# Trunk kernel: tensor-engine warm-up, two-stage weight prefetch, and moving the embedding transposes and the pooling projection in program order

A Trainium2 kernel in Tile, reviewed for correctness before it was run.

## The reference

~~~python
import jax
import jax.numpy as jnp
from jax import lax
import numpy as np
D_MODEL = 2048
BATCH = 1
SEQ = 256
DEPTH = 2
PLE_DIM = 256
D_FF = 4 * D_MODEL
N_EVEN = (DEPTH + 1) // 2
N_ODD = DEPTH // 2
NORM_EPS = 1e-6
POOL_WINDOWS = (2, 4, 8, 16)
POOL_GROUP = D_MODEL // 16
POOL_WIDTH = POOL_GROUP * len(POOL_WINDOWS)
GLA_HEADS = 4
GLA_WIDTH = D_MODEL - POOL_WIDTH
GLA_DV = GLA_WIDTH // GLA_HEADS
GLA_DK = GLA_DV // 2
GLA_QK = GLA_HEADS * GLA_DK
GLA_GATE_RANK = 16
GLA_TAU = 16.0
GLA_CHUNK = 64
EVEN_SPLITS = (POOL_WIDTH, POOL_WIDTH + GLA_QK, POOL_WIDTH + 2 * GLA_QK,
               POOL_WIDTH + 2 * GLA_QK + GLA_WIDTH, POOL_WIDTH + 2 * GLA_QK + 2 * GLA_WIDTH)
EVEN_IN = POOL_WIDTH + 2 * GLA_QK + 2 * GLA_WIDTH + GLA_GATE_RANK
EVEN_MIX = POOL_WIDTH + GLA_WIDTH
RWKV_HEAD = 64
RWKV_WIDTH = D_MODEL // 2
RWKV_HEADS = RWKV_WIDTH // RWKV_HEAD
RWKV_DECAY_RANK = 64
RWKV_A_RANK = 64
RWKV_GATE_RANK = 160
RWKV_SPLITS = (RWKV_WIDTH, 2 * RWKV_WIDTH, 3 * RWKV_WIDTH, 3 * RWKV_WIDTH + RWKV_DECAY_RANK,
               3 * RWKV_WIDTH + RWKV_DECAY_RANK + RWKV_A_RANK)
RWKV_IN = 3 * RWKV_WIDTH + RWKV_DECAY_RANK + RWKV_A_RANK + RWKV_GATE_RANK
RWKV_LN_EPS = 64e-5
DIL_WIDTH = D_MODEL - RWKV_WIDTH
DIL_HEAD = 128
DIL_HEADS = DIL_WIDTH // DIL_HEAD
DIL_PATTERNS = ((128, 1), (512, 4), (2048, 16))
DIL_BLOCK = 128
ROPE_THETA = 10000.0
ODD_IN = RWKV_IN + 3 * DIL_WIDTH
ODD_MIX = RWKV_WIDTH + DIL_WIDTH
kernel_name = 'hybrid_pool_gla_rwkv7_dilated_trunk'
def rmsnorm(x, g):
    xf = x.astype(jnp.float32)
    y = xf * lax.rsqrt(jnp.mean(xf * xf, axis=-1, keepdims=True) + NORM_EPS)
    return (y * g.astype(jnp.float32)).astype(x.dtype)
def shift_prev(h):
    return jnp.pad(h[:, :-1], ((0, 0), (1, 0), (0, 0)))
def pool_mixer(u, pool_w, pool_scale):
    S = u.shape[1]
    uf = u.astype(jnp.float32)
    cs = jnp.cumsum(uf, axis=1)
    outs = []
    for gi, w in enumerate(POOL_WINDOWS):
        lo, hi = gi * POOL_GROUP, (gi + 1) * POOL_GROUP
        c = cs[:, :, lo:hi]
        c_lag = jnp.pad(c, ((0, 0), (w, 0), (0, 0)))[:, :S]
        cnt = jnp.minimum(jnp.arange(1, S + 1), w).astype(jnp.float32)[None, :, None]
        pooled = (c - c_lag) / cnt - uf[:, :, lo:hi]
        outs.append(jnp.einsum('bsc,cd->bsd', pooled.astype(u.dtype), pool_w[gi]))
    return jnp.concatenate(outs, axis=-1) * pool_scale
def gla_chunked(q, k, v, gk):
    B, S, H, DK = q.shape
    DV = v.shape[-1]
    C = GLA_CHUNK
    n = S // C
    def to_chunks(t):
        return t.astype(jnp.float32).reshape(B, n, C, H, t.shape[-1]).transpose(1, 0, 3, 2, 4)
    qc = to_chunks(q) * (DK ** -0.5)
    kc, vc, gc = to_chunks(k), to_chunks(v), to_chunks(gk)
    causal = jnp.tril(jnp.ones((C, C), dtype=bool))
    def step(state, inp):
        qi, ki, vi, gi = inp
        b = jnp.cumsum(gi, axis=2)
        b_last = b[:, :, -1:, :]
        o_inter = jnp.einsum('bhcd,bhde->bhce', qi * jnp.exp(b), state)
        diff = jnp.where(causal[:, :, None], b[:, :, :, None, :] - b[:, :, None, :, :], -jnp.inf)
        att = jnp.einsum('bhid,bhjd,bhijd->bhij', qi, ki, jnp.exp(diff))
        o = o_inter + jnp.einsum('bhij,bhje->bhie', att, vi)
        state = state * jnp.exp(b_last)[:, :, 0, :, None] + jnp.einsum(
            'bhcd,bhce->bhde', ki * jnp.exp(b_last - b), vi)
        return state, o
    s0 = jnp.zeros((B, H, DK, DV), jnp.float32)
    _, o = lax.scan(step, s0, (qc, kc, vc, gc))
    return o.transpose(1, 0, 3, 2, 4).reshape(B, S, H, DV)
def rwkv7_time_mix(hc, mu, w0, w2, a0, a2, g2, k_k, k_a, r_k, ln_w, ln_b):
    B, S, _ = hc.shape
    f32 = jnp.float32
    hs = hc + (shift_prev(hc) - hc) * mu
    r, k, v, hw, ha, hg = jnp.split(hs, RWKV_SPLITS, axis=-1)
    w_log = -jax.nn.softplus(-(w0 + jnp.tanh(hw) @ w2).astype(f32)) - 0.5
    decay = jnp.exp(-jnp.exp(w_log))
    a = jax.nn.sigmoid((a0 + ha @ a2).astype(f32))
    g = jax.nn.sigmoid(hg) @ g2
    def heads(t):
        return t.astype(f32).reshape(B, S, RWKV_HEADS, RWKV_HEAD)
    kk = heads(k * k_k)
    kk = kk / jnp.maximum(jnp.linalg.norm(kk, axis=-1, keepdims=True), 1e-12)
    k_mod = k.astype(f32) * (1.0 + (a - 1.0) * k_a)
    rh, kh, vh, wh, ah = heads(r), heads(k_mod), heads(v), heads(decay), heads(a)
    a_vec = -kk
    b_vec = kk * ah
    def tm(t):
        return jnp.moveaxis(t, 1, 0)
    def step(state, inp):
        r_t, w_t, k_t, v_t, a_t, b_t = inp
        sa = jnp.einsum('bhvk,bhk->bhv', state, a_t)
        state = (state * w_t[:, :, None, :] + sa[..., None] * b_t[:, :, None, :]
                 + v_t[..., None] * k_t[:, :, None, :])
        y = jnp.einsum('bhvk,bhk->bhv', state, r_t)
        return state, y
    s0 = jnp.zeros((B, RWKV_HEADS, RWKV_HEAD, RWKV_HEAD), f32)
    _, y = lax.scan(step, s0, (tm(rh), tm(wh), tm(kh), tm(vh), tm(a_vec), tm(b_vec)))
    y = jnp.moveaxis(y, 0, 1)
    mean = jnp.mean(y, axis=-1, keepdims=True)
    var = jnp.mean(jnp.square(y - mean), axis=-1, keepdims=True)
    yn = ((y - mean) * lax.rsqrt(var + RWKV_LN_EPS)).reshape(B, S, RWKV_WIDTH) * ln_w + ln_b
    bonus = (jnp.sum(rh * kh * r_k, axis=-1, keepdims=True) * vh).reshape(B, S, RWKV_WIDTH)
    return ((yn + bonus) * g).astype(hc.dtype)
def rope(x, pos):
    half = x.shape[-1] // 2
    inv = ROPE_THETA ** (-jnp.arange(half, dtype=jnp.float32) / half)
    ang = pos.astype(jnp.float32)[:, None] * inv[None, :]
    cos = jnp.cos(ang)[None, :, None, :]
    sin = jnp.sin(ang)[None, :, None, :]
    xf = x.astype(jnp.float32)
    x1, x2 = xf[..., :half], xf[..., half:]
    return jnp.concatenate([x1 * cos - x2 * sin, x2 * cos + x1 * sin], axis=-1).astype(x.dtype)
def dilated_branch(q, k, v, window, dil):
    B, H, S, Dh = q.shape
    L = S // dil
    nb = -(-L // DIL_BLOCK)
    Lp = nb * DIL_BLOCK
    n_back = window // dil
    def sub(t):
        t = t.astype(jnp.float32).reshape(B, H, L, dil, Dh).transpose(0, 1, 3, 2, 4)
        t = jnp.pad(t, ((0, 0), (0, 0), (0, 0), (0, Lp - L), (0, 0)))
        return t.reshape(B, H, dil, nb, DIL_BLOCK, Dh)
    def with_prev(t):
        prev = jnp.pad(t, ((0, 0), (0, 0), (0, 0), (1, 0), (0, 0), (0, 0)))[:, :, :, :-1]
        return jnp.concatenate([prev, t], axis=4)
    qs = sub(q)
    kb, vb = with_prev(sub(k)), with_prev(sub(v))
    s = jnp.einsum('bhrnqd,bhrnkd->bhrnqk', qs, kb) * (Dh ** -0.5)
    qi = jnp.arange(DIL_BLOCK)[:, None]
    ki = jnp.arange(2 * DIL_BLOCK)[None, :]
    dist = qi + DIL_BLOCK - ki
    blk = jnp.arange(nb)[:, None, None]
    valid = (dist >= 0) & (dist <= n_back) & (blk * DIL_BLOCK + ki - DIL_BLOCK >= 0)
    s = jnp.where(valid, s, -jnp.inf)
    m = jnp.max(s, axis=-1)
    pexp = jnp.exp(s - m[..., None])
    l = jnp.sum(pexp, axis=-1)
    acc = jnp.einsum('bhrnqk,bhrnkd->bhrnqd', pexp, vb)
    def unsub(t):
        extra = t.shape[5:]
        t = t.reshape((B, H, dil, Lp) + extra)[:, :, :, :L]
        t = jnp.moveaxis(t, 2, 3)
        return t.reshape((B, H, S) + extra)
    return unsub(m), unsub(l), unsub(acc)
def dilated_attention(q, k, v):
    branches = [dilated_branch(q, k, v, w, d) for (w, d) in DIL_PATTERNS]
    m_max = jnp.max(jnp.stack([br[0] for br in branches]), axis=0)
    num = jnp.zeros(q.shape, jnp.float32)
    den = jnp.zeros(q.shape[:-1], jnp.float32)
    for m, l, acc in branches:
        c = jnp.exp(m - m_max)
        num = num + c[..., None] * acc
        den = den + c * l
    return num / den[..., None]
def even_mixer(h, w_in, w_out, pool_w, pool_scale, gate_w2, gate_b, gla_norm):
    B, S, _ = h.shape
    z = h @ w_in
    u, q, k, v, gout, glr = jnp.split(z, EVEN_SPLITS, axis=-1)
    a_out = pool_mixer(u, pool_w, pool_scale)
    gk = jax.nn.log_sigmoid((glr @ gate_w2 + gate_b).astype(jnp.float32)) / GLA_TAU
    o = gla_chunked(q.reshape(B, S, GLA_HEADS, GLA_DK), k.reshape(B, S, GLA_HEADS, GLA_DK),
                    v.reshape(B, S, GLA_HEADS, GLA_DV), gk.reshape(B, S, GLA_HEADS, GLA_DK))
    o = rmsnorm(o, gla_norm) * jax.nn.silu(gout.reshape(B, S, GLA_HEADS, GLA_DV).astype(jnp.float32))
    mix = jnp.concatenate([a_out.astype(h.dtype), o.reshape(B, S, GLA_WIDTH).astype(h.dtype)], axis=-1)
    return mix @ w_out
def odd_mixer(h, w_in, w_out, mu, w0, w2, a0, a2, g2, k_k, k_a, r_k, ln_w, ln_b):
    B, S, _ = h.shape
    z = h @ w_in
    hc, hd = z[..., :RWKV_IN], z[..., RWKV_IN:]
    c_out = rwkv7_time_mix(hc, mu, w0, w2, a0, a2, g2, k_k, k_a, r_k, ln_w, ln_b)
    q, k, v = jnp.split(hd, 3, axis=-1)
    pos = jnp.arange(S)
    q = rope(q.reshape(B, S, DIL_HEADS, DIL_HEAD), pos).transpose(0, 2, 1, 3)
    k = rope(k.reshape(B, S, DIL_HEADS, DIL_HEAD), pos).transpose(0, 2, 1, 3)
    v = v.reshape(B, S, DIL_HEADS, DIL_HEAD).transpose(0, 2, 1, 3)
    d_out = dilated_attention(q, k, v).transpose(0, 2, 1, 3).reshape(B, S, DIL_WIDTH)
    mix = jnp.concatenate([c_out.astype(h.dtype), d_out.astype(h.dtype)], axis=-1)
    return mix @ w_out
def setup_inputs(seed: int = 0) -> dict:
    key = jax.random.key(seed)
    ks = iter(jax.random.split(key, 40))
    f32 = jnp.float32
    def nrm(shape, scale):
        return jax.random.normal(next(ks), shape, f32) * scale
    def gain(shape):
        return 1.0 + 0.05 * jax.random.normal(next(ks), shape, f32)
    return {
        'x': nrm((BATCH, SEQ, D_MODEL), 1.0),
        'p': nrm((DEPTH, BATCH, SEQ, PLE_DIM), 1.0),
        'norm_mix_pre': gain((DEPTH, D_MODEL)),
        'norm_mix_post': gain((DEPTH, D_MODEL)),
        'norm_ffn_pre': gain((DEPTH, D_MODEL)),
        'norm_ffn_post': gain((DEPTH, D_MODEL)),
        'ev_w_in': nrm((N_EVEN, D_MODEL, EVEN_IN), D_MODEL ** -0.5),
        'ev_w_out': nrm((N_EVEN, EVEN_MIX, D_MODEL), EVEN_MIX ** -0.5),
        'pool_w': nrm((N_EVEN, len(POOL_WINDOWS), POOL_GROUP, POOL_GROUP), POOL_GROUP ** -0.5),
        'pool_scale': gain((N_EVEN, POOL_WIDTH)),
        'gla_gate_w2': nrm((N_EVEN, GLA_GATE_RANK, GLA_QK), GLA_GATE_RANK ** -0.5),
        'gla_gate_b': nrm((N_EVEN, GLA_QK), 0.1),
        'gla_norm': gain((N_EVEN, GLA_DV)),
        'od_w_in': nrm((N_ODD, D_MODEL, ODD_IN), D_MODEL ** -0.5),
        'od_w_out': nrm((N_ODD, ODD_MIX, D_MODEL), ODD_MIX ** -0.5),
        'rwkv_mu': jax.random.uniform(next(ks), (N_ODD, RWKV_IN), f32),
        'rwkv_w0': nrm((N_ODD, RWKV_WIDTH), 0.5) - 0.5,
        'rwkv_w2': nrm((N_ODD, RWKV_DECAY_RANK, RWKV_WIDTH), 0.5 * RWKV_DECAY_RANK ** -0.5),
        'rwkv_a0': nrm((N_ODD, RWKV_WIDTH), 0.1),
        'rwkv_a2': nrm((N_ODD, RWKV_A_RANK, RWKV_WIDTH), 0.5 * RWKV_A_RANK ** -0.5),
        'rwkv_g2': nrm((N_ODD, RWKV_GATE_RANK, RWKV_WIDTH), RWKV_GATE_RANK ** -0.5),
        'rwkv_k_k': 0.85 + nrm((N_ODD, RWKV_WIDTH), 0.05),
        'rwkv_k_a': gain((N_ODD, RWKV_WIDTH)),
        'rwkv_r_k': nrm((N_ODD, RWKV_HEADS, RWKV_HEAD), 0.1),
        'rwkv_ln_w': gain((N_ODD, RWKV_WIDTH)),
        'rwkv_ln_b': nrm((N_ODD, RWKV_WIDTH), 0.01),
        'ffn_up': nrm((DEPTH, D_MODEL, D_FF), D_MODEL ** -0.5),
        'ffn_down': nrm((DEPTH, D_FF, D_MODEL), D_FF ** -0.5),
        'ple_proj': nrm((DEPTH, PLE_DIM, D_MODEL), PLE_DIM ** -0.5),
        'ple_gate': nrm((DEPTH, D_MODEL, D_MODEL), D_MODEL ** -0.5),
        'ple_norm': gain((DEPTH, D_MODEL)),
    }
def reference(x, p, norm_mix_pre, norm_mix_post, norm_ffn_pre, norm_ffn_post,
              ev_w_in, ev_w_out, pool_w, pool_scale, gla_gate_w2, gla_gate_b, gla_norm,
              od_w_in, od_w_out, rwkv_mu, rwkv_w0, rwkv_w2, rwkv_a0, rwkv_a2, rwkv_g2,
              rwkv_k_k, rwkv_k_a, rwkv_r_k, rwkv_ln_w, rwkv_ln_b,
              ffn_up, ffn_down, ple_proj, ple_gate, ple_norm):
    for i in range(DEPTH):
        j = i // 2
        h = rmsnorm(x, norm_mix_pre[i])
        if i % 2 == 0:
            y = even_mixer(h, ev_w_in[j], ev_w_out[j], pool_w[j], pool_scale[j],
                           gla_gate_w2[j], gla_gate_b[j], gla_norm[j])
        else:
            y = odd_mixer(h, od_w_in[j], od_w_out[j], rwkv_mu[j], rwkv_w0[j], rwkv_w2[j],
                          rwkv_a0[j], rwkv_a2[j], rwkv_g2[j], rwkv_k_k[j], rwkv_k_a[j],
                          rwkv_r_k[j], rwkv_ln_w[j], rwkv_ln_b[j])
        x = x + rmsnorm(y, norm_mix_post[i])
        h = rmsnorm(x, norm_ffn_pre[i])
        y = jnp.square(jax.nn.relu(h @ ffn_up[i])) @ ffn_down[i]
        x = x + rmsnorm(y, norm_ffn_post[i])
        gate = jax.nn.sigmoid(rmsnorm(x, ple_norm[i]) @ ple_gate[i])
        x = x + (p[i] @ ple_proj[i]) * gate
    return x
_drawn_inputs = setup_inputs
def setup_inputs(seed=0):
    import zlib
    import numpy as np
    out = dict(_drawn_inputs(seed))
    spreads = {}
    factors = {'rwkv_k_k': 58.886, 'rwkv_ln_w': 2.822, 'rwkv_ln_b': 33.857, 'ple_norm': 6.507}
    for name, (base, spread) in spreads.items():
        noise = np.random.default_rng([zlib.crc32(name.encode()), seed]).standard_normal(out[name].shape)
        drawn = base * np.exp(spread * noise) if base else spread * noise
        out[name] = jnp.asarray(drawn.astype(out[name].dtype))
    for name, factor in factors.items():
        out[name] = (out[name] * factor).astype(out[name].dtype)
    return out
~~~

## The kernel before

This version passed the check below.

Parts that the change does not touch are left out, as marked.

~~~python
import math
from contextlib import ExitStack
import numpy as np
import concourse.bass as bass
import concourse.tile as tile
from concourse import mybir
F32 = mybir.dt.float32
F32R = mybir.dt.float32r
U8 = mybir.dt.uint8
AF = mybir.ActivationFunctionType
ALU = mybir.AluOpType
PSUM = bass.MemoryType.PSUM
P = 128
W = dict(low=1.12, rate=7.68, rate0=4.5, key=1.57, norm=4.95, ops0=3.36, ops1=2.68, operands=2.39, gram=1.28,
         inner=6.19, gate=19.12, inv0=1.69, inv=0.73, inv1=5.62, begin=8.78, load=1.83, block=2.25, half=1.4,
         blocks=1.8, values=0.17, keys=1.4, x=1.8, u=1.8, s=1.8, ln=5.06, sums=1.69, pair=1.91, stagger=6.75,
         rope=6.19, scores=13.39, softmax=8.44, attend=0.56, head=4.35)
VB, PB = 2, 4
EARLY = 30
S = 256
D = 2048
KT = D // P
FF = 8192
EPS = 1e-6
LN_EPS = 64e-5
KAPPA = math.exp(-0.5)
WINDOWS = (2, 4, 8, 16)
DILS = ((128, 1), (512, 4), (2048, 16))
LEVELS = (64, 32, 16, 8, 4, 2, 1)
VECS = {}
NVEC = 0
# ... lines 32 to 36 left out
CST = {}
NCST = 0
for _name, _n in (("ident", 128), ("band", 4 * 384), ("mask_g", 128), ("ones", 128), ("ones64", 128),
                  ("pick", 62), ("eye32", 1024), ("reset", 256), ("cos", 128), ("sin", 128), ("lnw", 384),
                  ("gla", 8 * 128)):
    CST[_name] = (NCST, _n)
    NCST += _n
def constants():
    i = np.arange(P)
    t = np.arange(S)
    out = {}
    out["ident"] = np.eye(P, dtype=np.float32)
    band = np.zeros((P, 4, 384), np.float32)
    for g, w in enumerate(WINDOWS):
# ... lines 51 to 85 left out
class Drive:
    def __init__(self):
        self.t, self.chains, self.streams = 0.0, [], []
    def chain(self, gen, wait=0.0, then=None):
        self.chains.append([self.t + wait, gen, then])
    def stream(self, gen, then=None):
        self.streams.append((gen, then))
    def run(self, until):
        while not until():
            for c in self.chains:
                if c[0] <= self.t:
                    break
            else:
                if not self.streams:
                    self.t = min(c[0] for c in self.chains)
                    continue
# ... lines 102 to 105 left out
                except StopIteration:
                    self.streams.pop(0)
                    if then:
                        then()
# ... lines 110 to 123 left out
class Trunk:
    def __init__(self, ctx, tc, a, out, parts=None, taps=None):
        self.tc, self.nc, self.a, self.out = tc, tc.nc, a, out
        self.parts, self.taps = parts, taps or {}
        pool = lambda name, bufs, **kw: ctx.enter_context(tc.tile_pool(name=name, bufs=bufs, **kw))
        self.const = pool("const", 1)
        self.keep = pool("keep", 1)
        self.wr, self.wh, self.wl = pool("wr", 5), pool("wh", 4), pool("wl", 4)
        self.tp = pool("tp", 18)
        self.acc = pool("acc", 3, space=PSUM)
        self.mp = pool("mp", 5, space=PSUM)
        self.small = pool("small", 3)
        self.gap = pool("gap", 1)
# ... lines 137 to 139 left out
        self.vec = self.const.tile([P, NVEC + 24], F32, name="vec")[:, :NVEC]
        nc.sync.dma_start(out=self.vec, in_=a["vec"])
        self.ident = self.const.tile([P, P], F32, name="ident")
        nc.sync.dma_start(out=self.ident, in_=self.cst("ident"))
        self.one = self.const.tile([P, P], F32, name="one")
        nc.vector.memset(self.one, 1.0)
        self.eps = self.const.tile([P, 2], F32, name="eps")
        nc.vector.memset(self.gap.tile([P, 16], F32, name="gap"), 0.0)
        nc.vector.memset(self.eps[:, 0:1], EPS)
        nc.vector.memset(self.eps[:, 1:2], LN_EPS)
        self.x = [[self.keep.tile([P, 512], F32, name=f"x{tt}{c}") for c in range(4)] for tt in range(2)]
        self.ls = None
        self.early = 0
        self.pending, self.loaded, self.led = [], [], 0
        self.load_x(0)
        if parts and parts[0] != "even":
            for c in range(1, 4):
                self.load_x(c)
    def load_x(self, c):
        for tt in range(2):
            self.nc.sync.dma_start(out=self.x[tt][c], in_=self.a["x"][tt * P:(tt + 1) * P, c * 512:(c + 1) * 512])
    def layer(self, i):
        if self.ls is not None:
            return
        nc = self.nc
        self.ls = ExitStack()
        lp = self.ls.enter_context(self.tc.tile_pool(name=f"ls{i}", bufs=1))
        pin = lp.tile([P, 2, 256], F32, name="pin")
        nc.sync.dma_start(out=pin, in_=self.a["p"][i].rearrange("(t p) n -> p t n", p=P))
        self.pT = []
        for k in range(2):
            ps = self.mp.tile([P, 512], F32, name="mp")
            for tt in range(2):
                nc.tensor.transpose(ps[:, tt * P:(tt + 1) * P], pin[:, tt, k * P:(k + 1) * P], self.ident)
            self.pT.append(self.newT())
            self.split(ps[:, :S], *self.pT[k])
        self.pp = [[lp.tile([P, 512], F32, name=f"pp{tt}{c}") for c in range(4)] for tt in range(2)]
        self.pp_done = 0
    def embed(self, i, upto):
        for c in range(self.pp_done, upto):
            self.bform(self.a["ple_proj"][i], self.pT, c * 512, 512,
                       lambda tt, ps: self.nc.scalar.copy(out=self.pp[tt][c], in_=ps))
        self.pp_done = upto
    def cst(self, name):
        o, n = CST[name]
        return self.a["cst"][:, o:o + n]
    def mask(self, out, name):
        n = CST[name][1]
        raw = self.wr.tile([P, 1024], F32, name="raw")
        self.nc.sync.dma_start(out=raw[:, :n], in_=self.cst(name))
        self.nc.vector.tensor_copy(out=out.rearrange("p l i -> p (l i)"), in_=raw[:, :n])
    def v(self, name, i):
        o, n = VECS[name]
        assert i < n
        return self.vec[:, o + i:o + i + 1]
    def tap(self, name, ap):
        if name in self.taps:
            self.nc.sync.dma_start(out=self.taps[name], in_=ap)
    def load(self, src):
        nc = self.nc
        _, a, n = src.shape
        raw = self.wr.tile([P, 1024], F32, name="raw")
        hi = self.wh.tile([P, 1024], F32R, name="hi")
        lo = self.wl.tile([P, 1024], F32R, name="lo")
        w = a * n
        with self.tc.high_priority(offset=self.early):
            nc.sync.dma_start(out=raw[:, :w].rearrange("p (a n) -> p a n", n=n), in_=src)
            nc.scalar.copy(out=hi[:, :w], in_=raw[:, :w])
            nc.vector.tensor_tensor(out=lo[:, :w], in0=raw[:, :w], in1=hi[:, :w].bitcast(F32), op=ALU.subtract)
        return (hi[:, :w].rearrange("p (a n) -> p a n", n=n), lo[:, :w].rearrange("p (a n) -> p a n", n=n))
    def split(self, ps, hi, lo, scale=None):
        nc = self.nc
        if scale is None:
            nc.scalar.copy(out=hi, in_=ps)
            nc.vector.tensor_tensor(out=lo, in0=ps, in1=hi.bitcast(F32), op=ALU.subtract)
        else:
            nc.scalar.mul(out=hi, in_=ps, mul=scale)
            nc.vector.scalar_tensor_tensor(out=lo, in0=ps, scalar=scale, in1=hi.bitcast(F32),
                                           op0=ALU.mult, op1=ALU.subtract)
    def newT(self):
        return Split(self.tp.tile([P, 2 * S], F32R, name="th"), S)
    def b_loads(self, w, c0, n, order=None):
        per, kts = max(1, 1024 // n), w.shape[0] // P
        return [lambda k=k: self.load(w[k * P:(k + min(per, kts - k)) * P, c0:c0 + n]
                                      .rearrange("(a p) n -> p a n", p=P)) for k in order or range(0, kts, per)]
    def a_loads(self, w, c0):
        return [lambda k=k: self.load(w[k * P:(k + 8) * P, c0:c0 + P].rearrange("(a p) n -> p a n", p=P))
                for k in range(0, w.shape[0] // P, 8)]
    def queue(self, loads):
        n = min(self.led, len(loads))
        self.pending += loads[n:]
        self.led -= n
    def lead(self, loads, n):
        assert not self.pending
        self.loaded += [f() for f in loads[:n]]
        self.led = n
    def take(self):
        while self.pending and len(self.loaded) < 3:
            self.loaded.append(self.pending.pop(0)())
        return self.loaded.pop(0)
    def bform_g(self, w, xT, c0, n, sink, joint=False, order=None):
        self.queue(self.b_loads(w, c0, n, order))
        return self.bform_run(w.shape[0] // P, xT, n, sink, joint, order)
    def bform_run(self, kts, xT, n, sink, joint, order):
        nc = self.nc
        per = max(1, 1024 // n)
        order = list(order or range(0, kts, per))
        if joint:
            both = self.acc.tile([P, 512], F32, name="acc").rearrange("p (t n) -> p t n", t=2)
            ps = [both[:, tt] for tt in range(2)]
        else:
            ps = [self.acc.tile([P, 512], F32, name="acc") for _ in range(2)]
        for k in order:
            wh, wl = self.take()
            n_k = min(per, kts - k)
            for j in range(n_k):
                xh, xl = xT[k + j]
                first, last = k == order[0] and j == 0, k == order[-1] and j == n_k - 1
                for tt in range(2):
                    t = slice(tt * P, (tt + 1) * P)
                    nc.tensor.matmul(ps[tt][:, :n], xh[:, t], wh[:, j], start=first and not (joint and tt), stop=False)
                    nc.tensor.matmul(ps[tt][:, :n], xh[:, t], wl[:, j], start=False, stop=False)
                    nc.tensor.matmul(ps[tt][:, :n], xl[:, t], wh[:, j], start=False, stop=last and not (joint and not tt))
                    if last and not joint:
                        sink(tt, ps[tt][:, :n])
                    yield 3 * (n + 32) / 2400
        if joint:
            sink(both)
    def bform(self, *args, **kw):
        for _ in self.bform_g(*args, **kw):
            pass
    def aform_g(self, w, xT, c0, sink):
        self.queue(self.a_loads(w, c0))
        return self.aform_run(w.shape[0] // P, xT, sink)
    def aform_run(self, kts, xT, sink):
        nc = self.nc
        ps = self.acc.tile([P, 512], F32, name="acc")[:, :S]
# ... lines 277 to 287 left out
    def aform2(self, w, xT, c0, sink):
        nc, kts = self.nc, w.shape[0] // P
        self.queue(self.a2_loads(w, c0))
        ps = [self.acc.tile([P, 512], F32, name="acc") for _ in range(2)]
# ... lines 292 to 302 left out
    def rstd(self, ssq, n, eps=0):
        nc = self.nc
        r = self.small.tile(list(ssq.shape), F32, name="rstd")
        nc.scalar.activation(out=r, in_=ssq, func=AF.Sqrt, bias=self.eps[:ssq.shape[0], eps:eps + 1], scale=1.0 / n)
        nc.vector.reciprocal(out=r, in_=r)
        return r
    def xT(self, gain, update=None, ks=range(KT)):
        nc = self.nc
        out = []
        for k in ks:
            if k % 4 == 0 and update:
                update(k // 4)
            ps = self.mp.tile([P, 512], F32, name="mp")
            for tt in range(2):
                nc.tensor.transpose(ps[:, tt * P:(tt + 1) * P],
                                    self.x[tt][k // 4][:, (k % 4) * P:(k % 4 + 1) * P], self.ident)
            out.append(self.newT())
            self.split(ps[:, :S], *out[-1], gain(k))
        return out
    def x_ms(self):
        nc = self.nc
        part = self.small.tile([P, 2, 4], F32, name="xpart")
        for c in range(4):
            for tt in range(2):
                junk = self.junk.tile([P, 512], F32, name="junk")
                nc.scalar.activation(out=junk, in_=self.x[tt][c], func=AF.Square, accum_out=part[:, tt, c:c + 1])
        ssq = self.small.tile([P, 2], F32, name="xssq")
        nc.vector.tensor_reduce(out=ssq, in_=part, axis=mybir.AxisListType.X, op=ALU.add)
        return ssq
    def gains(self, pool, row):
        g = pool.tile([P, D], F32, name="gbc")
        self.nc.sync.dma_start(out=g, in_=row.broadcast_to([P, D]))
        return g
    def note(self, part, tt, c, y):
        junk = self.junk.tile([P, 512], F32, name="junk")
        self.nc.scalar.activation(out=junk, in_=y, func=AF.Square, accum_out=part[:, tt, c:c + 1])
    def add_post(self, yg, part, eps=None, pre=None):
        nc = self.nc
        ssq = self.small.tile([P, 2], F32, name="yssq")
# ... lines 342 to 344 left out
        else:
            r = self.small.tile([P, 2], F32, name="rstd")
# ... lines 347 to 366 left out
    def ffn(self, i):
        nc, tc, a = self.nc, self.tc, self.a
        xT = self.turned
        with ExitStack() as st:
            hp = st.enter_context(tc.tile_pool(name=f"hp{i}", bufs=9))
            yp = st.enter_context(tc.tile_pool(name=f"yp{i}", bufs=1))
            h2p = st.enter_context(tc.tile_pool(name=f"h2{i}", bufs=2))
            y = [[yp.tile([P, 512], F32, name=f"y{tt}{c}") for c in range(4)] for tt in range(2)]
            up, down = a["ffn_up"][i], a["ffn_down"][i]
            NB, FB = 8, 8
            def up2(c0):
                h2 = h2p.tile([P, 512], F32, name="h2")
# ... lines 379 to 381 left out
                hi, lo = hp.tile([P, 512], F32R, name="hh"), hp.tile([P, 512], F32R, name="hl")
# ... lines 383 to 390 left out
            part = self.small.tile([P, 2, 4], F32, name="ypart")
            def gain(tt, c):
                nc.vector.tensor_tensor(out=y[tt][c], in0=y[tt][c], in1=g[:, c * 512:(c + 1) * 512], op=ALU.mult)
            def do_down(b, hT):
                for c in range(4):
                    def sink(tt, ps):
# ... lines 397 to 401 left out
                        if b == NB - 1:
                            self.note(part, tt, c, t)
                            if c < 3:
                                gain(tt, c)
                    self.bform(down[b * FB * P:(b + 1) * FB * P, :], hT, c * 512, 512, sink)
            prev = do_up(0)
            e = self.small.tile([P, 2], F32, name="eps_y")
# ... lines 409 to 417 left out
    def ple(self, i):
        nc, tc, a = self.nc, self.tc, self.a
        xT = self.turned
        with ExitStack() as st:
            gp = st.enter_context(tc.tile_pool(name=f"pg{i}", bufs=3))
            pp, r = self.pp, []
            for c0, n in ((0, 512), (512, 512), (1024, 512)) + (((1536, 512),) if i == 0 else ((1536, 256), (1792, 256))):
                def sink(tt, ps):
                    if not r:
                        r.append(self.rstd(self.x_ms(), D))
                    c, cs = c0 // 512, slice(c0 % 512, c0 % 512 + n)
                    x = self.x[tt][c][:, cs]
                    g = gp.tile([P, 512], F32, name="gate")[:, :n]
# ... lines 431 to 433 left out
                    if i == 1:
                        nc.sync.dma_start(out=self.out[tt * P:(tt + 1) * P, c0:c0 + n], in_=x)
                g = self.bform_g(a["ple_gate"][i], xT, c0, n, sink)
                if i == 0 and c0 == 1536:
                    self.turned = []
                    for k in range(0, 12, 2):
# ... lines 440 to 446 left out
    def rows(self, ssq):
        nc = self.nc
        r = self.rstd(ssq, D)
        ps = self.mp.tile([P, 512], F32, name="mp")
        for tt in range(2):
            dg = self.junk.tile([P, 512], F32, name="junk")
            nc.vector.tensor_scalar(out=dg[:, :P], in0=self.ident, scalar1=r[:, tt:tt + 1], scalar2=None, op0=ALU.mult)
            nc.tensor.matmul(ps[:, tt * P:(tt + 1) * P], self.one, dg[:, :P], start=True, stop=True)
        rb = self.rbp.tile([P, S], F32, name="rb")
        nc.scalar.copy(out=rb, in_=ps[:, :S])
        return r, rb
    def even(self):
        nc, tc, a = self.nc, self.tc, self.a
        H, DK, DV = 4, 192, 384
        UQ, QK, KK, VV, GO, GL = 0, 512, 1280, 2048, 3584, 5120
# ... lines 462 to 466 left out
        with ExitStack() as st:
            cp = st.enter_context(tc.tile_pool(name="ev_c", bufs=1))
            gp = st.enter_context(tc.tile_pool(name="ev_g", bufs=9))
            sp = st.enter_context(tc.tile_pool(name="ev_s", bufs=3))
            big = lambda: gp.tile([P, 1536], F32, name="g6")
            umask = cp.tile([P, 8, P], U8, name="umask")
            w2 = cp.tile([32, 768], F32, name="w2")
            nc.vector.memset(w2, 0.0)
            nc.sync.dma_start(out=w2[0:16, :], in_=a["gla_gate_w2"])
            ones = cp.tile([P, S], F32, name="ones")
            nc.vector.memset(ones, 1.0)
            pw = cp.tile([P, 4, P], F32, name="pw")
            gl = cp.tile([P, 2, 32], F32, name="gl")
            nc.vector.memset(gl, 0.0)
            sg3 = [sp.tile([P, DV], F32, name=f"sg3{tt}", bufs=1) for tt in range(2)]
# ... lines 482 to 486 left out
            def sink3(tt, ps):
                if not rr:
                    rr["r"], rr["rb"] = self.rows(self.x_ms())
                nc.scalar.mul(out=gl[:, tt, 0:16], in_=ps[:, DV:], mul=rr["r"][:, tt:tt + 1])
                gate(sg3[tt], ps[:, :DV], tt)
            self.bform(w, xT, GO + 3 * DV, DV + 16, sink3)
            self.mask(umask, "gla")
            nc.sync.dma_start(out=pw, in_=a["pool_w"].rearrange("g c d -> c g d"))
            r, rb = rr["r"], rr["rb"]
            ps = self.mp.tile([P, 512], F32, name="mp")
            for tt in range(2):
                nc.tensor.transpose(ps[0:32, tt * P:(tt + 1) * P], gl[:, tt], self.ident)
            glr = cp.tile([32, S], F32, name="glr")
            nc.scalar.copy(out=glr, in_=ps[0:32, :S])
            lmin, lneg, bsum = big(), big(), big()
            for j in range(6):
                ps = self.mp.tile([P, 512], F32, name="mp")
                nc.tensor.matmul(ps[:, :S], w2[:, j * P:(j + 1) * P], glr, start=True, stop=True)
                js = slice(j * S, (j + 1) * S)
                gb = self.v("gate_b", j)
# ... lines 507 to 511 left out
            nc.vector.tensor_tensor(out=lmin, in0=lmin, in1=lneg, op=ALU.subtract)
            for j in range(6):
                js = slice(j * S, (j + 1) * S)
                nc.vector.tensor_tensor_scan(out=bsum[:, js], data0=ones, data1=lmin[:, js], initial=0.0,
                                             op0=ALU.mult, op1=ALU.add)
            self.tap("bsum", bsum)
            qT, kT = big(), big()
            for dst, c0, sc in ((kT, KK, 1.0), (qT, QK, DK ** -0.5)):
                for j in range(0, 6, 2):
                    dv = dst[:, j * S:(j + 2) * S].rearrange("p (e t) -> p e t", e=2)
                    self.aform2(w, xT, c0 + j * P, lambda e, ps: self.add_parts(dv[:, e], ps))
                    nc.vector.scalar_tensor_tensor(out=dv, in0=dv, scalar=sc,
                                                   in1=rb[:, None, :].broadcast_to([P, 2, S]),
                                                   op0=ALU.mult, op1=ALU.mult)
            att = gp.tile([P, 3, H, P], F32, name="g6")
            nc.gpsimd.memset(att[:, 0:2], 0.0)
            zz = [cp.tile([P, 2, 2, S], F32, name=f"zz{n}") for n in range(2)]
# ... lines 529 to 542 left out
            def bank(n):
                return self.mp.tile([P, 512], F32, name="mp").rearrange("p (t h i) -> p t h i", h=H, i=n)
            def level(m):
# ... lines 546 to 551 left out
                nc.scalar.activation(out=t, in_=t, func=AF.Exp, scale=1.0 / 16)
                for s, src in ((0, kT), (1, qT)):
                    sv = src.rearrange("p (a two m) -> p a two m", two=2, m=m)
                    nc.vector.tensor_tensor(out=tv[:, :, s], in0=tv[:, :, s], in1=sv[:, :, s], op=ALU.mult)
                return t
# ... lines 557 to 586 left out
                    right = lambda ap: ap.rearrange("p h (a two m) -> p h a two m", two=2, m=m)[:, :, :, 1]
                    nc.vector.copy_predicated(
                        out=right(att[:, 0:2].rearrange("p t h i -> p (t h) i")),
                        mask=right(umask[:, n:n + 1]).broadcast_to([P, 2 * H, 64 // m, m]),
                        data=ps.rearrange("p t h (a m) -> p (t h) a m", m=m))
            self.tap("att", att.rearrange("p a h i -> p (a h i)"))
            u = gp.tile([P, 2, 512], F32, name="g6")
            self.bform(w, xT, UQ, 512, lambda tt, ps: nc.scalar.mul(out=u[:, tt], in_=ps, mul=r[:, tt:tt + 1]))
            band = gp.tile([P, 4, 384], F32, name="g6")
            nc.sync.dma_start(out=band, in_=self.cst("band").rearrange("p (g t) -> p g t", t=384))
            mixT = [None] * KT
            for g in range(4):
                ps = self.mp.tile([P, 512], F32, name="mp")
                cs = slice(g * P, (g + 1) * P)
                nc.tensor.matmul(ps[:, 0:P], u[:, 0, cs], band[:, g, 0:P], start=True, stop=True)
                nc.tensor.matmul(ps[:, P:S], u[:, 0, cs], band[:, g, P:S], start=True, stop=False)
                nc.tensor.matmul(ps[:, P:S], u[:, 1, cs], band[:, g, S:384], start=False, stop=True)
                pl = sp.tile([P, S], F32, name="pl")
                nc.scalar.copy(out=pl, in_=ps[:, :S])
                ps = self.mp.tile([P, 512], F32, name="mp")
                nc.tensor.matmul(ps[:, :S], pw[:, g], pl, start=True, stop=True)
                mixT[g] = self.newT()
                self.split(ps[:, :S], *mixT[g], scale=self.v("pool_scale", g))
            vv = [big() for _ in range(2)]
            for c in range(3):
                self.bform(w, xT, VV + 512 * c, 512,
                           lambda tt, ps: nc.scalar.mul(out=vv[tt][:, 512 * c:512 * (c + 1)], in_=ps,
                                                        mul=r[:, tt:tt + 1]))
            gn = cp.tile([P, DV], F32, name="gn")
            nc.sync.dma_start(out=gn, in_=a["gla_norm"].broadcast_to([P, DV]))
            oo = [big() for _ in range(2)]
            for h in range(H):
                for tt in range(2):
                    ps = self.mp.tile([P, 512], F32, name="mp")
                    hs = slice(h * DV, (h + 1) * DV)
                    if tt == 0:
                        nc.tensor.matmul(ps[:, :DV], att[:, 0, h], vv[0][:, hs], start=True, stop=True)
                    else:
                        nc.tensor.matmul(ps[:, :DV], att[:, 2, h], vv[0][:, hs], start=True, stop=False)
                        nc.tensor.matmul(ps[:, :DV], att[:, 1, h], vv[1][:, hs], start=False, stop=True)
                    ssq = self.small.tile([P, 1], F32, name="ssq1")
                    nc.scalar.activation(out=oo[tt][:, hs], in_=ps[:, :DV], func=AF.Square, accum_out=ssq)
# ... lines 629 to 633 left out
            for h in range(H):
                hs = slice(h * DV, (h + 1) * DV)
                def sink(tt, ps):
                    sg = sp.tile([P, DV], F32, name="sg")
                    gate(sg, ps, tt)
                    nc.vector.tensor_tensor(out=oo[tt][:, hs], in0=oo[tt][:, hs], in1=sg, op=ALU.mult)
                if h < 3:
                    self.bform(w, xT, GO + h * DV, DV, sink)
                else:
                    for tt in range(2):
                        nc.vector.tensor_tensor(out=oo[tt][:, hs], in0=oo[tt][:, hs], in1=sg3[tt], op=ALU.mult)
                for j in range(3):
                    ps = self.mp.tile([P, 512], F32, name="mp")
                    cs = slice((3 * h + j) * P, (3 * h + j + 1) * P)
                    for tt in range(2):
                        nc.tensor.transpose(ps[:, tt * P:(tt + 1) * P], oo[tt][:, cs], self.ident)
                    mixT[4 + 3 * h + j] = self.newT()
                    self.split(ps[:, :S], *mixT[4 + 3 * h + j])
        self.out_proj(mixT, a["ev_w_out"], 0)
    def odd(self):
# ... lines 654 to 656 left out
        MU_R, MU_K, MU_V = 4, 12, 20
# ... lines 658 to 660 left out
        xs = nc.dram_tensor("x_spill", (8, P, 512), F32).ap()
        def spill():
            for c in range(4):
                for tt in range(2):
                    nc.sync.dma_start(out=xs[4 * tt + c], in_=self.x[tt][c])
                    yield 0.0, 3.0
        co, dout = ([self.x[e][j // 2][:, (j % 2) * S:(j % 2 + 1) * S] for j in range(8)] for e in range(2))
        sc = nc.dram_tensor("rwkv_ops", (8, P, 4, S), F32).ap()
        gc = nc.dram_tensor("rwkv_grams", (8, P, 2, 4, 2, 64), F32).ap()
        ch = lambda t: t.rearrange("p (c t) -> p c t", t=64)
        mp = lambda: self.mp.tile([P, 512], F32, name="mp")
        H = [slice(64 * h, 64 * h + 64) for h in range(2)]
        mul = lambda o, x, y: nc.vector.tensor_tensor(out=o, in0=x, in1=y, op=ALU.mult)
        with ExitStack() as st:
            opened = lambda name, bufs, s=st: s.enter_context(tc.tile_pool(name=name, bufs=bufs))
            cp = opened("od_c", 1)
            def const(pool, name):
                t = pool.tile([P, CST[name][1]], F32, name=name)
                nc.sync.dma_start(out=t, in_=self.cst(name))
                return t
            mask = const(cp, "mask_g").rearrange("p (o t) -> p o t", o=2)
            def exact(pool, name):
                n = CST[name][1]
                raw, t = self.wr.tile([P, 1024], F32, name="raw"), pool.tile([P, n], F32R, name=name)
                nc.sync.dma_start(out=raw[:, :n], in_=self.cst(name))
                nc.scalar.copy(out=t, in_=raw[:, :n])
                return t
            sums = []
            L_all = cp.tile([P, 32, 64], F32, name="L_all")
            E_all = cp.tile([P, 32, 32], F32, name="E_all")
            decay = cp.tile([P, 8, 4], F32, name="decay")
            m0 = VECS["mu_l"][0]
            omu = cp.tile([P, 28], F32, name="omu")
# ... lines 694 to 696 left out
            oka = cp.tile([P, 8], F32, name="oka")
# ... lines 698 to 700 left out
            wa0 = cp.tile([P, 16], F32, name="wa0")
            nc.vector.tensor_scalar(out=wa0, in0=self.vec[:, o:o + 16], scalar1=0.5, scalar2=None, op0=ALU.mult)
            def shift(z, i, out):
                n = z.shape[0]
                nc.scalar.mul(out=out, in_=z, mul=omu[:n, i:i + 1])
                nc.vector.scalar_tensor_tensor(out=out[:, 1:], in0=z[:, :S - 1], scalar=self.vec[:n, m0 + i:m0 + i + 1],
                                               in1=out[:, 1:], op0=ALU.mult, op1=ALU.add)
            def shifted(i, out):
                def sink(ps):
                    z = self.junk.tile([P, 512], F32, name="junk")[:, :S]
                    mul(z, ps, rows["rb"])
                    shift(z, i, out())
                return sink
            def project(c0, i, out):
                return self.aform_g(w, xT, c0, shifted(i, out))
            def sigmoid(t, src, bias=0.0):
                nc.scalar.activation(out=t, in_=src, func=AF.Tanh, scale=0.5, bias=bias)
                nc.scalar.activation(out=t, in_=t, func=AF.Copy, scale=0.5, bias=0.5)
            vs = dout
            drive = Drive()
            self.early = EARLY
            st.enter_context(tc.manual_schedule(engines={mybir.EngineType.PE}))
            lgs = [cp.tile([P, S], F32R, name=n) for n in ("lgh", "lgl")]
            lhs = cp.tile([P, S], F32R, name="lhs")
            def stacked(pool, name, src):
                n = src.shape[0]
                raw, t = self.wr.tile([P, 1024], F32, name="raw"), pool.tile([P, 1024], F32R, name=name)
                for b in range(0, P, n):
                    nc.sync.dma_start(out=raw[b:b + n], in_=src)
                nc.scalar.copy(out=t, in_=raw)
                for b in range(n, P, 2 * n):
                    nc.vector.tensor_tensor(out=t[b:b + n], in0=raw[b:b + n], in1=t[b:b + n].bitcast(F32),
                                            op=ALU.subtract)
                return t
            with ExitStack() as sa:
# ... lines 736 to 742 left out
                zl = pa.tile([P, 2, 512], F32, name="zl")
                lws, las = ([pa.tile([P, S], F32R, name=n + m) for m in "hl"] for n in ("lw", "la"))
                inv = pa.tile([32, S], F32, name="inv")
                invs = [pa.tile([P, S], F32R, name=n) for n in ("invh", "invl")]
                for t in invs:
                    nc.gpsimd.memset(t.bitcast(F32), 0.0)
                bd = [pa.tile([P, 2, 4, 2, 64], F32, name=f"bd{n}") for n in range(2)]
                for t in bd:
                    nc.gpsimd.memset(t, 0.0)
                ks, e1s, e2s, rates = ([p8.tile([P, S], F32, name=n) for _ in range(8)] for n in ("k", "e1", "e2", "ra"))
                lz = rates[4:]
                done = dict(low=False, norms=0, ops=0)
                def low():
                    w2a2.extend(stacked(pa, n[5:], a[n]) for n in ("rwkv_w2", "rwkv_a2"))
                    for i in range(4):
                        ps = mp()
                        for tt in range(2):
                            nc.tensor.transpose(ps[:, tt * P:(tt + 1) * P], zl[:, tt, i * P:(i + 1) * P], self.ident)
                        shift(ps[:, :S], i, lz[i])
                        yield 0.22, 0.0
                    nc.scalar.activation(out=lz[0], in_=lz[0], func=AF.Tanh)
                    self.split(lz[0], *lws)
                    self.split(lz[1], *las)
                    sigmoid(lz[2], lz[2])
                    sigmoid(lz[3], lz[3])
                    self.split(lz[2], *lgs)
                    nc.scalar.copy(out=lhs, in_=lz[3])
                    nc.vector.tensor_tensor(out=lhs[64:], in0=lz[3][64:], in1=lhs[64:].bitcast(F32), op=ALU.subtract)
                def rate(p):
                    pc = slice(p * P, (p + 1) * P)
                    ps = mp()
                    for o, w_, l in ((0, w2a2[0], lws), (S, w2a2[1], las)):
                        for n in range(2):
                            nc.tensor.matmul(ps[:, o:o + S], w_[:, pc], l[n], start=n == 0, stop=n == 1)
                    cs = p2.tile([P, S], F32, name="cs")
# ... lines 778 to 783 left out
                    yield 0.44, 0.0
                pn = mp()
                def norm(p):
                    sq = p2.tile([P, S], F32, name="sq")
                    sqs = [p2.tile([P, S], F32R, name=n) for n in ("sqh", "sql")]
                    nc.scalar.activation(out=sq, in_=ks[p], func=AF.Square, scale=self.v("k_k", p))
                    self.split(sq, *sqs)
                    yield 0.0, W["norm"]
                    for n in range(2):
# ... lines 793 to 805 left out
                def operands(p):
                    sel = p2.tile([P, 2, 64], F32R, name="sel")
# ... lines 808 to 813 left out
                    op = ops_[p] = p3.tile([P, 4, S], F32, name="op")
# ... lines 815 to 833 left out
                def inner(p, r):
# ... lines 835 to 843 left out
                    g = pa.tile([P, 2, 4, 2, 64], F32, name="gram")
# ... lines 845 to 863 left out
                def new_r(p):
                    rs[p] = p2.tile([P, S], F32, name="r")
# ... lines 866 to 898 left out
            two = lambda shape, name: [c1.tile(shape, F32, name=f"{name}{n}") for n in range(2)]
            WW, ZZ = two([P, 4, 2, 2, 64], "W"), two([P, 2, 4, 64], "Z")
            BK = two([P, 4, P], "BK")
            XS, XU = two([P, 4, 2, 64], "XS"), two([P, 4, 2, 64], "XU")
            EB, LB, CD = two([P, 4, P], "EB"), two([P, 2, 4, 32], "LB"), two([P, 2, 4, 32], "CD")
# ... lines 904 to 910 left out
            dec = c1.tile([64, 8, 4, 2], F32, name="dec")
# ... lines 912 to 920 left out
            def gate_weights():
# ... lines 922 to 926 left out
                g2.append(c1.tile([P, 1024], F32R, name="g2l"))
                raw = self.wr.tile([P, 1024], F32, name="raw")
                nc.sync.dma_start(out=raw, in_=a["rwkv_g2"][0:128, :])
                nc.vector.tensor_tensor(out=g2[2], in0=raw, in1=g2[1].bitcast(F32), op=ALU.subtract)
            sb = tc.tile_pool(name="od_sub", bufs=1)
            pb = sb.__enter__()
            G, Dn = (pb.tile([P, 32, 32], F32, name=n) for n in ("G", "Dn"))
            nc.sync.dma_start(out=Dn, in_=self.cst("eye32").rearrange("p (t s) -> p t s", s=32))
            def invert():
# ... lines 936 to 939 left out
                for s in range(31):
                    tmp = pb.tile([P, 256], F32, name="tmp")
# ... lines 942 to 950 left out
            def pair(p):
# ... lines 952 to 970 left out
                Q = [[slice(64 * h + 32 * n, 64 * h + 32 * n + 32) for n in range(2)] for h in range(2)]
# ... lines 972 to 992 left out
                mean = self.small.tile([P, 2, 2], F32, name="mean")
# ... lines 994 to 1000 left out
                T = c2.tile([P, 3, P], F32, name="T")
# ... lines 1002 to 1007 left out
                for c in range(4):
# ... lines 1009 to 1011 left out
                    xx = c2.tile([P, P], F32, name="xx")
# ... lines 1013 to 1030 left out
                y = c2.tile([P, S], F32, name="y")
# ... lines 1032 to 1039 left out
                sp = c1.tile([P, 2, 2, S], F32R, name="sp")
                t1 = c1.tile([P, S], F32, name="t1")
# ... lines 1042 to 1065 left out
            def values(j):
                def sink(ps):
                    vts[j] = d1.tile([P, 2, S], F32, name="vt", bufs=VB)
# ... lines 1069 to 1078 left out
            def rope(j, c0, dst, n, scale, then=None):
                ro = []
                def rotate(ps):
# ... lines 1082 to 1084 left out
                    o = d1.tile([P, 2, 2, 2, 64], F32, name="ro")
                    for n, op in ((0, ALU.subtract), (1, ALU.add)):
                        t = d1.tile([P, 2, 2, 64], F32, name="rt")
# ... lines 1088 to 1091 left out
                def turn():
# ... lines 1093 to 1099 left out
                    dst[n] = d1.tile([P, 2, S], F32, name=n + "T")
# ... lines 1101 to 1104 left out
            def weigh(j, h, t):
# ... lines 1106 to 1111 left out
                pr = t["p"][h] = d2.tile([P, 384], F32, name="pr", bufs=PB)
                nc.vector.tensor_tensor(out=pr, in0=ps[:, :384], in1=lnw, op=ALU.add)
                mx = self.small.tile([P, 4], F32, name="mx")
# ... lines 1115 to 1174 left out
            for ts, shape, name in ((WW, [P, 4, 2, 2, 64], "W"), (ZZ, [P, 2, 4, 64], "Z"), (XS, [P, 4, 2, 64], "XS"),
                                    (XU, [P, 4, 2, 64], "XU"), (EB, [P, 4, P], "EB")):
                ts.append(c4.tile(shape, F32, name=name + "2"))
# ... lines 1178 to 1195 left out
    def out_proj(self, mixT, w, i, order=None):
        nc, tc = self.nc, self.tc
        self.layer(i)
        with tc.tile_pool(name=f"oy{i}", bufs=1) as yp:
            g = self.gains(yp, self.a["mix_post"][i:i + 1, :])
            y = [[yp.tile([P, 512], F32, name=f"y{tt}{c}") for c in range(4)] for tt in range(2)]
            part = self.small.tile([P, 2, 4], F32, name="ypart")
            for c in range(4):
                def sink(tt, ps):
                    self.note(part, tt, c, ps)
                    if tt == c == 0:
                        nc.scalar.activation(out=self.small.tile([P, 1], F32, name="root"), in_=part[:, 0, 0:1],
# ... lines 1208 to 1225 left out
_OUT = (1, S, D)
def arrays(inputs):
# ... lines 1228 to 1239 left out
    put("mu_l", np.concatenate([np.tile(mu[3072:3136], 2), np.tile(mu[3136:3200], 2), mu[3200:3328],
                                np.tile(mu[3328:3360], 4)]))
# ... lines 1242 to 1252 left out
def build(nc, arrs, parts=None, taps=()):
    aps = {}
    for n, v in arrs.items():
        aps[n] = nc.dram_tensor(f"in_{n}_dram", v.shape, mybir.dt.from_np(v.dtype), kind="ExternalInput").ap()
    out = nc.dram_tensor("out_0_dram", (S, D), F32, kind="ExternalOutput").ap()
    tp = {n: nc.dram_tensor(f"tap_{n}", shape, F32, kind="ExternalOutput").ap() for n, shape in taps}
# ... lines 1259 to 1270 left out
~~~

## The change

The change aims to keep the tensor engine fed. Ten throw-away matmuls on the ones tile run during the first loads so that the array's clock is already raised. Weight loading is divided into a DMA stage (`load`) that runs up to four blocks ahead and a high/low split stage (`parts_of`) that runs two ahead. The transposes of `p` move from `layer` to the first `embed` call, and the pooling projection `u` moves ahead of the q/k projections so that the tensor engine has work there.

~~~diff
--- before.py
+++ after.py
@@ -142,16 +142,19 @@
         self.ident = self.const.tile([P, P], F32, name="ident")
         nc.sync.dma_start(out=self.ident, in_=self.cst("ident"))
         self.one = self.const.tile([P, P], F32, name="one")
         nc.vector.memset(self.one, 1.0)
+        ps = self.mp.tile([P, 512], F32, name="mp")
+        for n in range(10):
+            nc.tensor.matmul(ps[:, :P], self.one, self.one, start=True, stop=True)
         self.eps = self.const.tile([P, 2], F32, name="eps")
         nc.vector.memset(self.gap.tile([P, 16], F32, name="gap"), 0.0)
         nc.vector.memset(self.eps[:, 0:1], EPS)
         nc.vector.memset(self.eps[:, 1:2], LN_EPS)
         self.x = [[self.keep.tile([P, 512], F32, name=f"x{tt}{c}") for c in range(4)] for tt in range(2)]
         self.ls = None
         self.early = 0
-        self.pending, self.loaded, self.led = [], [], 0
+        self.pending, self.fetched, self.loaded, self.led = [], [], [], 0
         self.load_x(0)
         if parts and parts[0] != "even":
             for c in range(1, 4):
                 self.load_x(c)
@@ -163,20 +166,21 @@
             return
         nc = self.nc
         self.ls = ExitStack()
         lp = self.ls.enter_context(self.tc.tile_pool(name=f"ls{i}", bufs=1))
-        pin = lp.tile([P, 2, 256], F32, name="pin")
-        nc.sync.dma_start(out=pin, in_=self.a["p"][i].rearrange("(t p) n -> p t n", p=P))
-        self.pT = []
-        for k in range(2):
-            ps = self.mp.tile([P, 512], F32, name="mp")
-            for tt in range(2):
-                nc.tensor.transpose(ps[:, tt * P:(tt + 1) * P], pin[:, tt, k * P:(k + 1) * P], self.ident)
-            self.pT.append(self.newT())
-            self.split(ps[:, :S], *self.pT[k])
+        self.pin = lp.tile([P, 2, 256], F32, name="pin")
+        nc.sync.dma_start(out=self.pin, in_=self.a["p"][i].rearrange("(t p) n -> p t n", p=P))
         self.pp = [[lp.tile([P, 512], F32, name=f"pp{tt}{c}") for c in range(4)] for tt in range(2)]
         self.pp_done = 0
     def embed(self, i, upto):
+        if not self.pp_done:
+            self.pT = []
+            for k in range(2):
+                ps = self.mp.tile([P, 512], F32, name="mp")
+                for tt in range(2):
+                    self.nc.tensor.transpose(ps[:, tt * P:(tt + 1) * P], self.pin[:, tt, k * P:(k + 1) * P], self.ident)
+                self.pT.append(self.newT())
+                self.split(ps[:, :S], *self.pT[k])
         for c in range(self.pp_done, upto):
             self.bform(self.a["ple_proj"][i], self.pT, c * 512, 512,
                        lambda tt, ps: self.nc.scalar.copy(out=self.pp[tt][c], in_=ps))
         self.pp_done = upto
@@ -195,16 +199,18 @@
     def tap(self, name, ap):
         if name in self.taps:
             self.nc.sync.dma_start(out=self.taps[name], in_=ap)
     def load(self, src):
+        _, a, n = src.shape
+        raw, w = self.wr.tile([P, 1024], F32, name="raw"), a * n
+        with self.tc.high_priority(offset=self.early):
+            self.nc.sync.dma_start(out=raw[:, :w].rearrange("p (a n) -> p a n", n=n), in_=src)
+        return raw, w, n
+    def parts_of(self, raw, w, n):
         nc = self.nc
-        _, a, n = src.shape
-        raw = self.wr.tile([P, 1024], F32, name="raw")
         hi = self.wh.tile([P, 1024], F32R, name="hi")
         lo = self.wl.tile([P, 1024], F32R, name="lo")
-        w = a * n
         with self.tc.high_priority(offset=self.early):
-            nc.sync.dma_start(out=raw[:, :w].rearrange("p (a n) -> p a n", n=n), in_=src)
             nc.scalar.copy(out=hi[:, :w], in_=raw[:, :w])
             nc.vector.tensor_tensor(out=lo[:, :w], in0=raw[:, :w], in1=hi[:, :w].bitcast(F32), op=ALU.subtract)
         return (hi[:, :w].rearrange("p (a n) -> p a n", n=n), lo[:, :w].rearrange("p (a n) -> p a n", n=n))
     def split(self, ps, hi, lo, scale=None):
@@ -229,14 +235,16 @@
         n = min(self.led, len(loads))
         self.pending += loads[n:]
         self.led -= n
     def lead(self, loads, n):
-        assert not self.pending
-        self.loaded += [f() for f in loads[:n]]
+        assert not self.pending and not self.fetched
+        self.loaded += [self.parts_of(*f()) for f in loads[:n]]
         self.led = n
     def take(self):
-        while self.pending and len(self.loaded) < 3:
-            self.loaded.append(self.pending.pop(0)())
+        while self.pending and len(self.fetched) + len(self.loaded) < 4:
+            self.fetched.append(self.pending.pop(0)())
+        while self.fetched and len(self.loaded) < 2:
+            self.loaded.append(self.parts_of(*self.fetched.pop(0)))
         return self.loaded.pop(0)
     def bform_g(self, w, xT, c0, n, sink, joint=False, order=None):
         self.queue(self.b_loads(w, c0, n, order))
         return self.bform_run(w.shape[0] // P, xT, n, sink, joint, order)
@@ -514,8 +522,10 @@
                 js = slice(j * S, (j + 1) * S)
                 nc.vector.tensor_tensor_scan(out=bsum[:, js], data0=ones, data1=lmin[:, js], initial=0.0,
                                              op0=ALU.mult, op1=ALU.add)
             self.tap("bsum", bsum)
+            u = gp.tile([P, 2, 512], F32, name="g6")
+            self.bform(w, xT, UQ, 512, lambda tt, ps: nc.scalar.mul(out=u[:, tt], in_=ps, mul=r[:, tt:tt + 1]))
             qT, kT = big(), big()
             for dst, c0, sc in ((kT, KK, 1.0), (qT, QK, DK ** -0.5)):
                 for j in range(0, 6, 2):
                     dv = dst[:, j * S:(j + 2) * S].rearrange("p (e t) -> p e t", e=2)
@@ -589,10 +599,8 @@
                         out=right(att[:, 0:2].rearrange("p t h i -> p (t h) i")),
                         mask=right(umask[:, n:n + 1]).broadcast_to([P, 2 * H, 64 // m, m]),
                         data=ps.rearrange("p t h (a m) -> p (t h) a m", m=m))
             self.tap("att", att.rearrange("p a h i -> p (a h i)"))
-            u = gp.tile([P, 2, 512], F32, name="g6")
-            self.bform(w, xT, UQ, 512, lambda tt, ps: nc.scalar.mul(out=u[:, tt], in_=ps, mul=r[:, tt:tt + 1]))
             band = gp.tile([P, 4, 384], F32, name="g6")
             nc.sync.dma_start(out=band, in_=self.cst("band").rearrange("p (g t) -> p g t", t=384))
             mixT = [None] * KT
             for g in range(4):
~~~

## The check

The check is the build for the chip, then a run in the instruction-level simulator with its race detector on. The run must end, and the outputs must be finite and agree with the reference within bounds. The ways it can end:

A. it passes
B. a data race: two accesses to the same memory (SBUF, PSUM or DRAM) that nothing orders, a PSUM bank conflict among them
C. a semaphore race: a wait that different increments can meet, or an increment or clear that is not ordered with a wait and can change what the wait sees
D. deadlock or hang: instructions wait on each other for ever, whether the build finds the cycle, the simulator stops, or the run times out
E. NaN or inf turns up in an output or on the way
F. wrong values: finite, but they differ from the reference by more than the check allows
G. a read of memory that was never written or still holds another tile's data, or an access out of bounds
H. the build refuses the kernel: no space, an operand or instruction that the hardware rules do not allow, or a check of the builder such as low-precision accumulation
I. the chip stops the program with an error

## The review, before the run

**Prefetch queue (most changed logic).** Blocks move `pending` → `fetched` → `loaded`, always `pop(0)` and `append`, so weight order is kept.
- `take` cannot pop an empty list. If `pending` has entries and the rest is empty, up to four are fetched and one or two split. If only `fetched` has entries, the second loop moves them.
- With `lead(loads, 3)`, the next `take` sees 0+3 < 4, fetches one, splits none and pops. Order still holds.
- `queue` and `led` are untouched.

**Slots of `raw` (wr, 5).** After a `take`, at most one block is in `loaded` (two right after a `lead(loads, 3)`) and two in `fetched`. Inside the next one, `fetched` reaches 3, or 4 from empty. `mask`, `exact`, `stacked` and `gate_weights` run between takes, and in the visible code each block's raw tile is read right after it is loaded, so about 2+1 are live. Both cases fit in 5.

**Slots of `hi`/`lo` (4 each).** Two are loaded (three after a `lead(loads, 3)`), one of which is then taken, and its matmuls precede the next `take` in program order. This is no more than the old look-ahead of three. Program order is therefore feasible, and the manually ordered PE stream in `odd` cannot close a cycle through these pools.

**The stronger assertion.** `assert not self.pending and not self.fetched` would stop the build if `lead` ran while the last blocks of a projection were fetched but unsplit. The old assertion allowed up to two unconsumed blocks. In a sink called at `last`, every `take` is done and `fetched` is empty. The callers are not shown, so this rests on that usual placement.

**`load` now returns `(raw, w, n)`.** The visible callers are the lambdas of `b_loads` and `a_loads`, consumed only through `take` and `lead`. Both apply `parts_of`. `stacked`, `exact` and the g2 code use `self.wr` directly. `hi` and `lo` are computed from the same raw tile with the same operations, so numerics do not change.

**`u` earlier (ev_g, 9 slots of `g6`).** `lmin` and `lneg` end at the subtract and scan in the visible code. During the levels `bsum`, `u`, `qT`, `kT` and `att` are held: five, leaving four for level tiles instead of five. A level returns one `t`; one or two alive at once fit. Later `att`, `u`, `band`, two `vv` and two `oo` make seven, as before. `r` is bound before the new position (`r, rb = rr["r"], rr["rb"]`), and `xT` is still live. `u` is written whole by the two sinks before the band matmuls read it.

**`tp` (18).** In `even`, 16 `xT` plus the pooling `mixT` tiles already exceed 18. The later VV and GO projections use `acc`, not `mp`, so they can run past the waiting splits and free `xT`. Two pooling outputs plus three tiles of h=0 hold all five `mp` banks, yet nothing that frees `xT` needs one. The move of `u` does not alter this.

**`pT` in `embed`.** Allocation moves later, so 16 + 2 still bounds it. `pin` lives in the layer's pool, which also holds the `pp` tiles that `embed` writes. `layer` resets `pp_done` to 0, so layer 1 builds its own `pT`. Repeated calls with `pp_done > 0` reuse it. A use of `pT` before the first `embed` would be stale, but its visible reader is `embed`.

**Warm-up.** `self.one` is memset before the matmuls read it. They write 128 fp32 columns, 512 B of one 2 KiB bank, each with `start=True, stop=True`. The Trainium skill's PSUM page says a start matmul clears the bits for its bank and overwrites, so nothing leaks into the bank's next owner if that owner begins with a start matmul in every quadrant it writes. PE writes land in issue order. The tile is never read, like the existing `gap` tile. PSUM stays at 3 + 5 = 8 banks.

**Races, NaN, space.** No manual semaphores and no new SBUF tile appear; all buffers remain tracked tiles.

Least trust: the unseen level code's demand on `g6` with `u` held, then the unseen `lead` calls.

A 0.83, B 0.01, C 0.01, D 0.06, E 0.01, F 0.02, G 0.02, H 0.03, I 0.01

Forecast: A.

## The result

The version passed the check. It also gave the right result on a Trainium2 chip.

## Which parts matter

Each of these was run through the same check:

- the change without its part at lines 146 to 146 (from `self.eps = self.const.tile([P, 2], F32, name="eps")`) of the kernel before: passed the check
- the change without its part at lines 167 to 179 (from `pin = lp.tile([P, 2, 256], F32, name="pin")`) of the kernel before: passed the check

## Why

The warm-up, the prefetch queue, the move of `u` and the move of `pT` each rest on something different.

**Warm-up matmuls.** Two things make them harmless.
- `nc.vector.memset(self.one, 1.0)` stands before them in the code, so the operand is written first.
- Each carries `start=True, stop=True` and their tile is never read. The bank comes from the existing `mp` pool, so PSUM stays at 3 + 5 = 8 banks. The Trainium skill's page "PSUM — Partial Sum Buffer" says a start matmul clears the accumulation bits of its bank and overwrites. The next owner's start matmul therefore finds nothing of these ten in its sums.

Placing them above the memset would have read memory never written. A ninth bank for them would not fit. The run without this part also passed, so the rest of the change does not depend on it.

**The prefetch queue.** Every block that `lead` does not preload goes `pending`, `fetched`, `loaded`, always by `pop(0)` and `append`, so the order of weights is that of `queue`.
- From empty, with four or more blocks pending, `take` fetches four raw tiles, splits two and pops one. That leaves two unsplit and one split.
- Each later `take`, while blocks are pending, brings the unsplit count to three and back to two. The peak of four, or three with a raw tile borrowed between takes, fits in the five slots of `wr`.
- In the steady state one split block waits while one is in use, and the next `take` splits one more. That stays within the four slots of `wh` and of `wl`.

Small slips would show. Popping from the wrong end would pair a block with another K range: where the shapes are equal, finite but wrong values (not run). Leaving `f()` bare in `lead` would put a triple where `wh, wl = self.take()` unpacks two, and the build would stop (not run).

**The stronger assertion.** `assert not self.pending and not self.fetched` held at every `lead` call, since the build finished. Which calls there are is not visible.

**The move of `u`.**
- The read of `r` is legal because `r, rb = rr["r"], rr["rb"]` stands earlier.
- `xT` is still read by later projections, so its tiles are alive.
- `u` is now held across the levels. With `bsum`, `qT`, `kT` and `att` that is five of nine `g6` slots, where it was four. Four remain for the level tiles, and the build found no deadlock over slots.
- Weights stay paired only if no `lead` for another projection comes just before the new `self.bform(w, xT, UQ, ...)`. `queue` skips `self.led` loads of whichever projection is queued next. The right output shows that the pairing held.

**The move of `pT`.** `pin` and `pp` live in the same layer pool, and `layer` sets `self.pp_done = 0`. The first `embed` of each layer therefore builds its own `pT`, and later calls with a positive count reuse it. Dropping that line would stop the build at the first `embed`, since nothing earlier sets `self.pp_done` (not run). The run without this part also passed.

**What stays open.** No run took out the queue rewrite or the move of `u` alone. Both were present in every passing run of this change, so the evidence shows that they work, not how much room they leave. The free `g6` slots at the deepest level depend on code that is not printed. No timing is shown, so nothing says whether any of the four moves makes the kernel faster.

## On a chip

A simulator pass leaves open whether real PSUM accumulation bits and real timing behave as modelled; the PSUM page cited above says mistakes with those bits give wrong numbers and no error. Here the version also gave the right result on a Trainium2 chip. Whether the ten matmuls raise the array's clock is not shown.

## The review in hindsight

The forecast was right. What decided it was counting: four raw tiles at most against five slots, one split block waiting and one in use against four, five held `g6` tiles against nine, and eight PSUM banks before and after.

Two steps were looser than they read. "`queue` and `led` are untouched" is true of their text, but moving a projection can change which `queue` call follows a `lead`. The line `n = min(self.led, len(loads))` skips loads of whichever projection comes next, and this pairing was never traced for the new place of `u`.

"In a sink called at `last`, every `take` is done and `fetched` is empty" need not hold if another projection is queued behind it before its last `take`. `bform_g` and `aform_g` queue at the call, before their generator runs, so `take` can already have fetched blocks of the next one. The review did mark the callers as unseen and put `lead` and `g6` among the places of least trust, which was fair.

## What to carry to other kernels

When a prefetch queue gains a stage, count the most tiles alive in each stage from the empty start, from the steady state and from any preload path, and compare each with its pool's slots. When a consumer moves in program order, check anything paired with it by order alone, such as blocks preloaded for the next call, and the slots it now holds across the code it jumped over. For throw-away matmuls, check that their operand is written first, that their bank comes from a tracked pool, that nothing reads it, and that the next owner begins with a start matmul in every quadrant it writes.
